# A change to a kernel

A Trainium2 kernel in raw Bass. Each change is traced through the code before it is run; then its result is given, and at the end why.

## The inputs

From the reference program:

~~~python
D_MODEL = 1024
BATCH = 1
SEQ = 256
DEPTH = 2
D_MIX = 2 * D_MODEL
SSD_WIDTH = D_MIX // 2
SSD_HEAD_DIM = 64
SSD_HEADS = SSD_WIDTH // SSD_HEAD_DIM
SSD_GROUPS = 2
SSD_STATE = 64
SSD_CONV = 4
SSD_CHUNK = 128
D_XBC = SSD_WIDTH + 2 * SSD_GROUPS * SSD_STATE
D_SSD_IN = SSD_WIDTH + D_XBC + SSD_HEADS
MLSTM_WIDTH = D_MIX // 4
MLSTM_HEAD_DIM = 128
MLSTM_HEADS = MLSTM_WIDTH // MLSTM_HEAD_DIM
MLSTM_CONV = 4
MLSTM_CHUNK = 128
D_MLSTM_IN = 2 * MLSTM_WIDTH + 2 * MLSTM_HEADS
RWKV_WIDTH = D_MIX // 4
RWKV_HEAD_DIM = 64
RWKV_HEADS = RWKV_WIDTH // RWKV_HEAD_DIM
RWKV_DECAY_RANK = 64
RWKV_AAA_RANK = 64
RWKV_GATE_RANK = 128
D_RWKV_IN = 3 * RWKV_WIDTH + RWKV_DECAY_RANK + RWKV_AAA_RANK + RWKV_GATE_RANK
D_IN = D_SSD_IN + D_MLSTM_IN + D_RWKV_IN
D_FF = 2816
FFN_HALF = 0.5
EPS = 1e-6
RWKV_GN_EPS = 64e-5
_first_inputs = first_inputs
_narrow_inputs = first_inputs
DEPTH_2 = 1
ATTN_WIDTH = D_MODEL // 2
CONV_WIDTH = D_MODEL - ATTN_WIDTH
HEAD_DIM = 64
CONV_K = 3
def setup_inputs(seed=0):
    out = dict(first_inputs(seed))
    for name, value in second_inputs(seed + 1).items():
        if name != "x":
            out[name + "_2"] = value
    return out
def setup_inputs(seed=0):
    import zlib
    import numpy as np
    out = dict(_drawn_inputs(seed))
    spreads = {}
    factors = {}
    for name, (base, spread) in spreads.items():
        noise = np.random.default_rng([zlib.crc32(name.encode()), seed]).standard_normal(out[name].shape)
        drawn = base * np.exp(spread * noise) if base else spread * noise
        out[name] = jnp.asarray(drawn.astype(out[name].dtype))
    for name, factor in factors.items():
        out[name] = (out[name] * factor).astype(out[name].dtype)
    return out
~~~

## The kernel

This version passes the check below. Parts that the changes do not touch are left out, as marked.

~~~python
from contextlib import ExitStack
import numpy as np
import concourse.bass as bass
from concourse import mybir
F32 = mybir.dt.float32
I32 = mybir.dt.int32
F32R = mybir.dt.float32r
ALU = mybir.AluOpType
ACT = mybir.ActivationFunctionType
AX = mybir.AxisListType
T = 256
D = 1024
KT = D // 128
FF = 2816
NF = FF // 128
# ... lines 16 to 24 left out
def columns(spec):
    at, out = 0, {}
# ... lines 27 to 36 left out
LC, LN = columns(LAYER_SPEC)
# ... lines 38 to 67 left out
IN_TILES = ([RW0 + 128 * i for i in range(14)] + [ML0 + 128 * i for i in range(4)] + [2048, 2176]
# ... lines 69 to 72 left out
        self.sem, self.n, self.at = sem, 0, {}
    def up(self, *event):
        self.n += 1
        if event:
            self.at[event] = self.n
        return self.sem, 1
    def on(self, *event):
        return self.sem, self.at[event] if Signal.known else 1
    def last(self):
        return self.sem, self.n
    def clear(self):
        self.n, self.at = 0, {}
class Blank:
    def wait_ge(self, sem, n):
        return self
    def then_inc(self, sem, n):
        return self
    def matmul(self, *a, **k):
        return self
    def transpose(self, *a, **k):
        return self
    def activation(self, *a, **k):
        return self
    def tensor_tensor(self, *a, **k):
        return self
    def tensor_scalar(self, *a, **k):
        return self
    def scalar_tensor_tensor(self, *a, **k):
        return self
# ... lines 102 to 115 left out
        self.do, self.passed = engine, {}
    def wait_ge(self, sem, n):
        if n > self.passed.get(id(sem), 0):
            self.passed[id(sem)] = n
            self.do.wait_ge(sem, n)
# ... lines 121 to 123 left out
        before = len(out)
# ... lines 125 to 186 left out
def hybrid_kernel(nc, xin, wst, lp, sp2, cst, out):
    ctx = ExitStack()
    with ctx:
        def sb(name, shape, dt=F32):
            return ctx.enter_context(nc.sbuf_tensor(name, shape, dt))
        def sem(name):
            return ctx.enter_context(nc.semaphore(name))
        signals = []
        def sig(name):
            signals.append(Signal(sem(name)))
            return signals[-1]
        in_act, in_dve, in_pool = sig("in_act"), sig("in_dve"), sig("in_pool")
        w_act, w_dve, w_pool = sig("w_act"), sig("w_dve"), sig("w_pool")
        f_pe, f_act, f_dve, f_pool = sig("f_pe"), sig("f_act"), sig("f_dve"), sig("f_pool")
        p_pe, p_act, p_dve, p_pool = sig("p_pe"), sig("p_act"), sig("p_dve"), sig("p_pool")
        s_pe, s_act, s_dve, s_pool = sig("s_pe"), sig("s_act"), sig("s_dve"), sig("s_pool")
        r_pe, r_act, r_dve, r_pool = sig("r_pe"), sig("r_act"), sig("r_dve"), sig("r_pool")
        l_pe, l_act, l_dve = ([sig(f"l_{n}{j}") for j in range(4)] for n in ("pe", "act", "dve"))
# ... lines 205 to 217 stand in the diff
        LP = sb("LP", [128, LN])
        SP2 = sb("SP2", [128, SN])
        C = sb("C", [128, CN])
        TT2 = sb("TT2", [128, 3, T])
        SM = sb("SM", [128, 192])
        SQ = sb("SQ", [128, 2, T])
        ACC = sb("ACC", [128, T])
        MOD = sb("MOD", [128, 72])
        KP = sb("KP", [128, 64])
        with ExitStack() as part_a:
            def sa(name, shape, dt=F32):
                return part_a.enter_context(nc.sbuf_tensor(name, shape, dt))
# ... lines 230 to 242 left out
            UP = sa("UP", [128, 3, T + 1])
            XC = sa("XC", [128, 12, T])
            RW = sa("RW", [128, 8 * T])
            Y = sa("Y", [128, 16, T])
        with ExitStack() as part_d:
            def sr(name, shape):
                return part_d.enter_context(nc.sbuf_tensor(name, shape, F32R))
            for i, q in enumerate((LATE, RV, ML, XP, YV, GG, MS, AD, BC)):
                sr(f"skip{i}", list(q.shape))
            XEr, BIGr, _, XMr, _, XCr = (sr(n, list(q.shape)) for n, q in (
                ("XEr", XE), ("BIGr", BIG), ("skip9", COL), ("XMr", XM), ("skip10", UP), ("XCr", XC)))
        with ExitStack() as part_b:
            def sf(name, shape, dt=F32):
# ... lines 256 to 270 stand in the diff
            RV2 = sf("RV2", [128, 3072])
            XP2 = sf("XP2", [128, 3, T + 2])
            MS2 = sf("MS2", [128, 2048])
            Y2 = sf("Y2", [128, 8, T])
# ... lines 275 to 280 left out
        def lpc(name, i=0, p=slice(0, 128)):
            return LP[p, LC[name] + i:LC[name] + i + 1]
# ... lines 283 to 288 stand in the diff
        place = {key: i for i, key in enumerate(plan)}
        splits = [i for i, (name, l, what) in enumerate(plan) if in_parts(name, what)]
        turn = {i: q for q, i in enumerate(splits)}
        slot, first_of = [], 0
        for q, i in enumerate(splits):
            if plan[i][0] == "w_out" and plan[i][2][1] == 0:
                first_of = q
            slot.append((q - first_of) % AHEAD)
# ... lines 297 to 303 left out
        def turn_of(name, l, what):
            return turn[place[name, l, what]]
# ... lines 306 to 359 left out
        def three(e, o, q, cols, xh, xl, first, last):
            s = slot[q]
# ... lines 362 to 367 stand in the diff
            e.wait_ge(*signal.last())
            e.do.tensor_scalar(y.bitcast(I32), v.bitcast(I32), -0.5, 1597463007.0, ALU.mult, ALU.add).then_inc(*signal.up())
# ... lines 370 to 428 left out
        def x_low_on(f, k):
# ... lines 430 to 433 left out
            return o_dve.on("xnl", f // 2, k) if f in (1, 3) else f_dve.on("xnl", f - 1, k)
        def pe_ffn(e, f):
            gu, dn, l = ffn_names(f)
# ... lines 437 to 456 stand in the diff
                    e.wait_ge(*sums_on(f)[1])
                    e.wait_ge(s_c, 16)
                    if f == 2:
                        e.wait_ge(*f_dve.on("add", f - 1, 6))
                    pe_rstd_sums(e, f_pe, ("sums", f), bank[6], [(ACC[:, :], SQ[:, 1, :])])
                if f < 4 and j == 1:
                    e.wait_ge(*f_dve.on("rstd", f))
                    if f == 2:
# ... lines 465 to 474 stand in the diff
                    for k in range(11):
# ... lines 476 to 483 stand in the diff
        def act_ffn(e, f):
            gu, dn, l = ffn_names(f)
            for j in range(NF):
                act_high(e, turn_of(gu, l, ("pair", j)) + AHEAD)
                if f < 4 and j == 1:
                    e.wait_ge(*f_pe.on("rows", f))
                    e.do.activation(ACC[:, :], bank[7][:, 0:T], ACT.Copy).then_inc(*f_act.up("rstd", f))
                if f == 4:
                    if j >= 2:
                        e.wait_ge(*f_dve.on("conv", j - 2))
                    else:
                        e.wait_ge(*f_dve.on("pads"))
# ... lines 496 to 501 stand in the diff
                    act_hidden(e, f, j - 2)
            act_tanh(e, f, NF - 1)
            act_hidden(e, f, NF - 2)
            act_hidden(e, f, NF - 1)
            for n in range(KT):
                for h in range(2):
                    if h == 1:
                        src = X2 if f == 4 else X
                        e.wait_ge(*f_dve.on("add", f, n))
# ... lines 511 to 513 left out
                        if f == 3:
                            if n >= 2:
                                e.wait_ge(*f_pool.on("sum2", n - 2))
                            e.do.activation(FA[:, n % 2, :], X[:, n, :], ACT.Square, scale=spc("fn", n)).then_inc(*f_act.up("sq2", n))
                        elif f < 3:
                            if f == 1:
                                e.wait_ge(*landed_lp(1))
                            e.do.activation(XNH[:, n, :], X[:, n, :], ACT.Copy, scale=lpc("n1" if f == 1 else "nm", n)).then_inc(*f_act.up("xnh", f, n))
                    q = turn_of(dn, l, ("rows", n, h)) + AHEAD
                    act_high(e, q)
        def act_tanh(e, f, j):
            if f == 4:
# ... lines 526 to 543 stand in the diff
            e.wait_ge(*f_dve.last())
            if f == 4:
                e.do.tensor_tensor(hs, hs, g, ALU.mult).then_inc(*f_dve.up("h", f, j))
            else:
                e.do.scalar_tensor_tensor(hs, g, 0.5, hs, ALU.mult, ALU.mult).then_inc(*f_dve.up("h", f, j))
        def dve_conv(e, j):
            q = FP[:, 2 * (j % 2):2 * (j % 2) + 2, :]
            e.wait_ge(*f_act.on("taken", 4, j))
# ... lines 552 to 555 left out
            for d, ch, a, event in ((FA[:, j % 2, :], 22 + j, 1, "conv_g"), (HT[:, j % 3, :], j, 0, "conv")):
                e.do.tensor_scalar(d, q[:, a, 2:T + 2], spc("fw", 88 + ch), spc("fb", ch), ALU.mult, ALU.add).then_inc(*f_dve.up())
                e.wait_ge(*f_dve.last())
                e.do.scalar_tensor_tensor(d, q[:, a, 0:T], spc("fw", ch), d, ALU.mult, ALU.add).then_inc(*f_dve.up())
                e.wait_ge(*f_dve.last())
                e.do.scalar_tensor_tensor(d, q[:, a, 1:T + 1], spc("fw", 44 + ch), d, ALU.mult, ALU.add).then_inc(*f_dve.up(event, j))
        def dve_ffn(e, f):
            gu, dn, l = ffn_names(f)
            if f == 4:
                e.wait_ge(*b_act.on("xnh2", 0))
                e.do.memset(FP[:, :, 0:2], 0.0).then_inc(*f_dve.up("pads"))
                e.wait_ge(*f_dve.last())
# ... lines 568 to 580 stand in the diff
                    dve_gated(e, f, j - 1)
            dve_gated(e, f, NF - 1)
            for n in range(KT):
# ... lines 584 to 595 stand in the diff
                                                   ALU.mult, ALU.subtract).then_inc(*f_dve.up("xnl", f, n))
                    q = turn_of(dn, l, ("rows", n, h)) + AHEAD
                    dve_low(e, q)
        def pool_hidden(e, f, j):
            e.wait_ge(*f_act.on("hh", f, j))
            e.do.tensor_tensor(HL[:, j, :], HT[:, j % 3, :], HH[:, j, :].bitcast(F32), ALU.subtract).then_inc(*f_pool.up("hl", f, j))
        def pool_ffn(e, f):
            gu, dn, l = ffn_names(f)
# ... lines 604 to 639 left out
        def tile_bank(i):
            return bank[2 + i % 4] if i < 14 else bank[i % 2]
# ... lines 642 to 653 left out
        def pe_proj(e, l):
            f = 2 * l
            for i in range(43):
                n, s, b = i // 2, i % 2, tile_bank(i)
# ... lines 658 to 666 stand in the diff
                            e.wait_ge(*p_act.on("first", l, i - 2))
                            if ada_at(i - 2) is not None:
                                e.wait_ge(*p_dve.on("ada", l, ada_at(i - 2)))
                        if n < EARLY:
                            e.wait_ge(*low_on(turn_of("w_in", l, ("two", n))))
                        else:
                            e.wait_ge(*landed(place["w_in", l, ("two", n)]))
                            e.wait_ge(*p_dve.on("normed", l, 4))
                    if i < 40:
                        for kt in range(4 * half, 4 * half + 4):
                            at = slice(kt * 256 + s * 128, kt * 256 + s * 128 + 128)
# ... lines 678 to 684 stand in the diff
                        if half:
                            m.then_inc(*p_pe.up("tile", l, i))
# ... lines 687 to 697 stand in the diff
                        if i >= 40:
                            e.wait_ge(*p_act.on("first", l, 38))
                            e.wait_ge(*p_dve.on("ada", l, n - 1))
# ... lines 701 to 703 left out
                        m.then_inc(*p_pe.up("ada", l, n))
                    yield
        def act_proj(e, l):
            for i in range(43):
                yield
                if split_at(i):
                    act_high(e, turn_of("w_in", l, ("two", i // 2)) + AHEAD)
                if i == 1:
                    e.wait_ge(*p_pe.on("rows", l))
                    e.do.activation(ACC[:, :], bank[1][:, 0:T], ACT.Copy).then_inc(*p_act.up("rstd", l))
# ... lines 714 to 719 stand in the diff
                        e.wait_ge(*p_pe.on("ada", l, ada_at(i)))
                if is_conv(i):
                    e.wait_ge(*p_dve.on("start", l))
                    if i >= 18:
                        e.wait_ge(*p_dve.on("xpads", l))
                    if i >= 21:
                        e.wait_ge(*p_dve.on("second", l, i - 3))
                    e.do.activation(padded(i)[:, 3:T + 3], tile_bank(i)[:, 0:T], ACT.Copy).then_inc(*p_act.up("first", l, i))
                if is_gate(i):
                    e.do.activation(Y[:, i - 28, :], tile_bank(i)[:, 0:T], ACT.Copy, scale=0.5).then_inc(*p_act.up())
                    e.wait_ge(*p_dve.on("fourth" if i < 31 else "second", l, i - 3))
# ... lines 731 to 739 stand in the diff
                e.wait_ge(*p_pool.on("sub", l, i))
                e.do.scalar_tensor_tensor(o, o, lpc("mu", i), UP[:, i % 3, 1:T + 1], ALU.mult, ALU.add).then_inc(*p_dve.up("second", l, i))
            elif i < 28:
# ... lines 743 to 745 left out
                e.wait_ge(*p_act.on("first", l, i))
                e.do.tensor_scalar(o, q[:, 3:T + 3], lpc(wn, 3 * nt + wb), lpc(bn, wb), ALU.mult, ALU.add).then_inc(*p_dve.up())
# ... lines 748 to 755 left out
                    e.do.scalar_tensor_tensor(Y[:, o, :], q, 1.0, Y[:, o, :], ALU.add, ALU.mult).then_inc(*p_dve.up("second", l, i))
                else:
                    e.do.tensor_scalar(Y[:, o, :], q, 0.5, 0.5, ALU.mult, ALU.add).then_inc(*p_dve.up("second", l, i))
# ... lines 759 to 804 left out
        def pool_proj(e, l):
            for step in range(86):
# ... lines 807 to 821 left out
                if 8 <= n < 20:
                    at = place["w_ada_2", 0, ("two", 12 * l + n - 8)]
# ... lines 824 to 835 left out
        up = UP[:, :, :].rearrange("p n t -> p (n t)")
# ... lines 837 to 841 left out
        hs = XC[:, 8:12, :]
        def colv(c, i):
            return COL[:, c * 192 + i * 64:c * 192 + i * 64 + 64]
# ... lines 845 to 851 stand in the diff
                    m = e.do.matmul(o, LP[:, at:at + 64], XN[:, kt, :], start=kt == 0, stop=kt == KT - 1)
            m.then_inc(*s_pe.up("gates", l))
# ... lines 854 to 856 left out
            e.wait_ge(*s_act.on("li", l))
# ... lines 858 to 920 left out
        def act_scan(e, l):
# ... lines 922 to 935 left out
            for h in range(4):
# ... lines 937 to 962 left out
                e.do.activation(den, b[:, 256:512], ACT.Abs).then_inc(*s_act.up("den", l, h))
# ... lines 964 to 967 left out
            e.do.activation(hs, Y[:, 8:12, :], ACT.Square).then_inc(*s_act.up("sq", l))
            yield
            yield
            yield
            for h in range(4):
                e.wait_ge(*s_dve.on("normed", l, h))
                e.do.activation(XCr[:, 8 + h, :], Y[:, 8 + h, :], ACT.Copy).then_inc(*s_act.up("yh", l, 8 + h))
            yield
        def dve_scan(e, l):
            b = bank[6]
            yield
# ... lines 979 to 981 left out
            e.wait_ge(*s_act.on("ex", l))
# ... lines 983 to 1059 left out
            dve_rsqrt(e, s_dve, b[:, 0:8], 8, 1.0 / 128, EPS, 104, ("rstd", l))
            yield
            for h in range(4):
                o = Y[:, 8 + h, :]
                e.wait_ge(*s_pe.on("rstd rows", l, h // 2))
                e.do.scalar_tensor_tensor(o, o, lpc("mn", h), b[:, h % 2 * T:h % 2 * T + T], ALU.mult, ALU.mult).then_inc(*s_dve.up("normed", l, h))
# ... lines 1066 to 1077 stand in the diff
            e.do.tensor_tensor(yl, Y[:, k, :], yh.bitcast(F32), ALU.subtract).then_inc(*signal.up("yl", l, k))
        def pool_y_low(e, high, signal, l, k):
            yh, yl = y_parts(k)
            e.wait_ge(*high.on("yh", l, k))
            e.do.tensor_tensor(yl, Y[:, k, :], yh.bitcast(F32), ALU.subtract).then_inc(*signal.up("yl", l, k))
# ... lines 1083 to 1098 left out
        def pe_rwkv(e, l):
# ... lines 1100 to 1110 left out
            for j in range(4):
                e.wait_ge(*r_act.on("lora", l, j))
                at = LC["gup"] + 128 * j
# ... lines 1114 to 1208 left out
                e.do.tensor_scalar(kn[:, j, :], k_[:, j, :], lpc("kk", j), None, ALU.mult).then_inc(*r_dve.up("kn", l, j))
# ... lines 1210 to 1277 left out
        def pe_lane(e, l, j):
# ... lines 1279 to 1281 left out
            for c in range(2):
# ... lines 1283 to 1325 left out
                for i in range(2):
                    at = c * 512 + (2 * j + i) * 64
# ... lines 1328 to 1351 left out
                for i in range(2):
# ... lines 1353 to 1355 left out
                    at = c * 512 + h * 64
# ... lines 1357 to 1399 left out
                e.do.tensor_tensor(h2(XT), idv, h2(b[:, 0:256]), ALU.subtract).then_inc(*dve.up("X", l, c, 0))
# ... lines 1401 to 1408 left out
                    e.do.tensor_tensor(XX[:, 0:w], XX[:, 0:w], b[:, 0:w], ALU.subtract).then_inc(*dve.up("X", l, c, lev))
# ... lines 1410 to 1490 left out
        pair_bank = (bank[7], bank[0])
# ... lines 1492 to 1498 stand in the diff
                    if g > c:
                        e.wait_ge(*d_pe.last())
# ... lines 1501 to 1697 left out
        def dve_ahead(e, l):
            for n in range(3):
                if n == 0:
                    for j in range(4):
                        e.wait_ge(*l_pe[j].on("Y", l, 1))
                    e.wait_ge(*s_pe.on("rstd rows", l, 1))
# ... lines 1704 to 1706 left out
        def pe_out_part(e, l, n, i0, i1):
            q = out_turn(l, n)
# ... lines 1709 to 1716 stand in the diff
            for n in range(2):
                e.wait_ge(*low_on(out_turn(l, n)))
                e.wait_ge(*(d_dve.on("normed", l, 7) if n == 0 else p_act.on("first", l, 39)))
# ... lines 1720 to 1725 left out
        def act_out(e, l):
            for n in range(KT):
                e.wait_ge(*o_dve.on("add", l, n))
                if n >= 2:
                    e.wait_ge(*o_pool.on("sum", l, n - 2))
                e.do.activation(SQ[:, n % 2, :], X[:, n, :], ACT.Square).then_inc(*o_act.up("sq", l, n))
                e.do.activation(XNH[:, n, :], X[:, n, :], ACT.Copy, scale=lpc("n2", n)).then_inc(*o_act.up("xnh", l, n))
                act_high(e, out_turn(l, n) + AHEAD)
# ... lines 1734 to 1739 stand in the diff
                    *o_dve.up("xnl", l, n))
                dve_low(e, out_turn(l, n) + AHEAD)
# ... lines 1742 to 1794 left out
        def act_begin2(e):
            for k in range(KT):
                e.wait_ge(*b_dve.on("h", k))
                e.do.activation(XNH[:, k, :], TT2[:, k % 3, :], ACT.Copy).then_inc(*b_act.up("xnh", k))
        def pool_begin2(e):
            for k in range(KT):
                e.wait_ge(*b_act.on("xnh", k))
                e.do.tensor_tensor(XNL[:, k, :], TT2[:, k % 3, :], XNH[:, k, :].bitcast(F32), ALU.subtract).then_inc(*b_pool.up("xnl", k))
        qf, kf = (BIG2[:, 1024 * i:1024 * i + 1024].rearrange("p (n t) -> p n t", t=T) for i in range(2))
        uf, cf, bf = (BIG2[:, 2048 + 1024 * i:3072 + 1024 * i].rearrange("p (n t) -> p n t", t=T) for i in range(3))
        vK = BIG2[:, 5120:6144].rearrange("p (c n) -> p c n", c=2)
# ... lines 1806 to 1819 stand in the diff
                    if n in (4, 5):
                        c, ws = slice(s * 128, s * 128 + 128), slice(k * 256, k * 256 + 256)
                        e.do.matmul(b[:, 0:256], XNH[:, k, c], WH[:, slot[q], ws], start=k == 0, stop=False)
                        e.do.matmul(b[:, 0:256], XNL[:, k, c], WH[:, slot[q], ws], start=False, stop=False)
# ... lines 1824 to 1830 stand in the diff
                yield
        def act_project2(e):
            for i in range(24):
                n, s, b = i // 2, i % 2, bank[i % 2]
                yield
                if s:
                    act_high(e, turn_of("w_in_2", 0, ("two", n)) + AHEAD)
                e.wait_ge(*q_pe.on("tile", i))
                if n in (4, 5):
# ... lines 1840 to 1852 stand in the diff
                yield
                if i % 2:
                    pool_low_part(e, turn_of("w_in_2", 0, ("two", i // 2)) + AHEAD)
# ... lines 1856 to 1859 left out
        def pe_attend(e, j):
            sx, pt, mx, su = attend_views(j)
# ... lines 1862 to 1868 stand in the diff
                yield
                yield
# ... lines 1871 to 1922 left out
        def dve_conv2(e):
            for j in range(4):
# ... lines 1925 to 1935 left out
                e.wait_ge(*c_dve.last())
                e.do.tensor_tensor(o, o, bf[:, j, :], ALU.mult).then_inc(*c_dve.up("y", j))
# ... lines 1938 to 1946 stand in the diff
            e.wait_ge(*b_dve.on("x2", KT - 1))
# ... lines 1948 to 1957 left out
        def act_norm2(e, i):
# ... lines 1959 to 1967 left out
            for n in range(4):
                yh, yl = y2_parts(4 * i + n)
# ... lines 1970 to 1972 left out
        def y2_low(e, signal, i, n):
            yh, yl = y2_parts(4 * i + n)
            e.wait_ge(*n_act[i].on("yh", n))
            e.do.tensor_tensor(yl, Y2[:, 4 * i + n, :], yh.bitcast(F32), ALU.subtract).then_inc(*signal.up("yl", n))
# ... lines 1977 to 1993 left out
            yield
# ... lines 1995 to 2011 stand in the diff
            for m in range(KT):
                if m == 6:
                    e.wait_ge(*low_on(turn_of("w_out_2", 0, ("two", 3))))
                if m >= 6:
                    e.wait_ge(*b_dve.on("add", m - 6))
                pe_out2_part(e, m, 4 if m < 6 else 0, KT)
        def act_out2(e):
            for m in range(KT):
                e.wait_ge(*b_dve.on("add", m))
                if m >= 2:
                    e.wait_ge(*b_pool.on("sum", m - 2))
                e.do.activation(SQ[:, m % 2, :], X2[:, m, :], ACT.Square).then_inc(*b_act.up("sq", m))
                if m % 2:
                    act_high(e, turn_of("w_out_2", 0, ("two", m // 2)) + AHEAD)
# ... lines 2026 to 2031 stand in the diff
                    dve_low(e, turn_of("w_out_2", 0, ("two", m // 2)) + AHEAD)
        def pool_out2(e):
            for m in range(KT):
                e.wait_ge(*b_act.on("sq", m))
                pool_sum(e, b_pool, m, ("sum", m))
                if m % 2:
                    pool_low_part(e, turn_of("w_out_2", 0, ("two", m // 2)) + AHEAD)
# ... lines 2039 to 2210 left out
def lay_weights(w):
    plan = blocks()
    out = np.zeros((len(plan), 128, SLOT), np.float32)
    for i, (name, l, what) in enumerate(plan):
# ... lines 2215 to 2225 left out
        else:
            n = what[1]
            if name == "w_in":
                cols = [IN_TILES[2 * n], IN_TILES[2 * n + 1]]
            else:
                cols = [256 * n, 256 * n + 128]
# ... lines 2232 to 2284 left out
    def put(name, v, at=0):
# ... lines 2286 to 2321 left out
~~~

## The check

Each version is built for the chip and then run in the instruction-level simulator with its race detector on. The run must end, and the outputs must be finite and agree with the reference within bounds. A version can fail by a data race, a semaphore race, a deadlock, NaN or inf, wrong values, a read of memory that it has not written, or a refusal by the build. The simulator fills memory that was never written with NaN and refuses most reads of bytes that still belong to an earlier tile. The race detector takes semaphore waits and drains, with what follows from them, as order. Queue order serves between TensorE's matmuls and transposes, except in the row-tile case below; on another engine it does not order a compute instruction's write after an earlier compute instruction's read, whatever the distance. It also counts as data races, when nothing orders them, two engines on one PSUM bank and 32-partition quadrant, reads included; two matmuls from different row tiles of one tiling mode into one bank and quadrant; and two Pool instructions in which different Q7 cores both read or both write the same 16 partitions, the cores being counted from each operand's start partition. A wait on an engine's compute instruction covers its earlier compute instructions. Most reads of SBUF or PSUM bytes last written under another tensor's name are refused, padding included.

## Change 1, to the kernel above

~~~diff
--- before.py
+++ after.py
@@ -205,13 +205,14 @@
         d_pe, d_act, d_dve, d_pool = sig("d_pe"), sig("d_act"), sig("d_dve"), sig("d_pool")
         o_pe, o_act, o_dve, o_pool = sig("o_pe"), sig("o_act"), sig("o_dve"), sig("o_pool")
         b_pe, b_act, b_dve, b_pool = sig("b_pe"), sig("b_act"), sig("b_dve"), sig("b_pool")
-        q_pe, q_act = sig("q_pe"), sig("q_act")
+        q_pe, q_act, q_dve = sig("q_pe"), sig("q_act"), sig("q_dve")
         a_pe, a_act, a_dve = ([sig(f"a_{n}{j}") for j in range(4)] for n in ("pe", "act", "dve"))
         n_pe, n_act, n_dve, n_pool = ([sig(f"n_{n}{j}") for j in range(2)] for n in ("pe", "act", "dve", "pool"))
         c_dve, m_act, m_dve = sig("c_dve"), sig("m_act"), sig("m_dve")
         s_c, s_c2, s_x, s_v, s_lp, s_sp, s_out = (sem(n) for n in ("s_c", "s_c2", "s_x", "s_v", "s_lp", "s_sp", "s_out"))
         s_slot = [sem(f"s_slot{i}") for i in range(NSLOT)]
-        bank = [ctx.enter_context(nc.psum_tensor(f"bank{i}", [128, 512], F32)) for i in range(8)]
+        PS = ctx.enter_context(nc.psum_tensor("PS", [128, 8, 512], F32))
+        bank = [PS[:, i, :] for i in range(8)]
         ring = sb("ring", [128, NSLOT, SLOT])
         X = sb("X", [128, KT, T])
         XN = sb("XN", [128, KT, T])
@@ -256,15 +257,14 @@
                 return part_b.enter_context(nc.sbuf_tensor(name, shape, dt))
             WH = sf("WH", [128, AHEAD, SLOT], F32R)
             WL = sf("WL", [128, AHEAD, SLOT], F32R)
-            XNH = sf("XNH", [128, KT, T], F32R)
-            XNL = sf("XNL", [128, KT, T], F32R)
+            XNP = sf("XNP", [128, KT, 2, T], F32R)
             with ExitStack() as part_c:
-                HT = part_c.enter_context(nc.sbuf_tensor("HT", [128, 3, T], F32))
+                GU = part_c.enter_context(nc.sbuf_tensor("GU", [128, 3, 2, T], F32))
+                TH = part_c.enter_context(nc.sbuf_tensor("TH", [128, 2, 2, T], F32))
                 GT = part_c.enter_context(nc.sbuf_tensor("GT", [128, 2, T], F32))
                 FP = part_c.enter_context(nc.sbuf_tensor("FP", [128, 4, T + 2], F32))
                 FA = part_c.enter_context(nc.sbuf_tensor("FA", [128, 4, T], F32))
-                HH = part_c.enter_context(nc.sbuf_tensor("HH", [128, NF, T], F32R))
-                HL = part_c.enter_context(nc.sbuf_tensor("HL", [128, NF, T], F32R))
+                HP = part_c.enter_context(nc.sbuf_tensor("HP", [128, NF, 2, T], F32R))
             with ExitStack() as part_e:
                 BIG2r = part_e.enter_context(nc.sbuf_tensor("BIG2r", [128, 24 * T], F32R))
             BIG2 = sf("BIG2", [128, 24 * T])
@@ -283,6 +283,9 @@
         def spc(name, i=0):
             return SP2[:, SC[name] + i:SC[name] + i + 1]
         X2 = XN
+        XNH, XNL, HH, HL, HT = XNP[:, :, 0, :], XNP[:, :, 1, :], HP[:, :, 0, :], HP[:, :, 1, :], GU[:, :, 1, :]
+        def both(x):
+            return x.rearrange("p s t -> p (s t)")
         sh1, sc1, gt1, sh2, sc2, gt2 = (MOD[:, 8 * i:8 * i + 8] for i in range(6))
         g1, g2 = MOD[:, 56:64], MOD[:, 64:72]
         plan = blocks()
@@ -362,6 +365,10 @@
             e.do.matmul(o, WH[:, s, cols], xh, start=first, stop=False)
             e.do.matmul(o, WH[:, s, cols], xl, start=False, stop=False)
             return e.do.matmul(o, WL[:, s, cols], xh, start=False, stop=last)
+        def wide(e, o, q, cols, x, first, last):
+            s = slot[q]
+            e.do.matmul(o, WH[:, s, cols], x, start=first, stop=False)
+            return e.do.matmul(o[:, 0:T], WL[:, s, cols], x[:, 0:T], start=False, stop=last)
         def dve_rsqrt(e, signal, src, n, scale, bias, at, event, floor=False):
             v, y, t = (SM[:, at + i * n:at + i * n + n] for i in range(3))
             e.do.tensor_scalar(v, src, scale, bias, ALU.mult, ALU.max if floor else ALU.add).then_inc(*signal.up(*event, "read"))
@@ -437,20 +444,27 @@
             for j in range(NF):
                 q, b = turn_of(gu, l, ("pair", j)), bank[j % 6]
                 e.wait_ge(*low_on(q))
-                if j >= 6:
-                    e.wait_ge(*(f_act.on("taken", f, j - 6) if f == 4 else f_dve.on("taken", f, j - 6)))
+                if f < 4 and j >= 4:
+                    e.wait_ge(*f_dve.on("taken", f, j - 4))
+                elif j >= 6:
+                    e.wait_ge(*f_act.on("taken", f, j - 6))
                 elif f in (1, 3):
-                    e.wait_ge(*o_dve.on("add", f // 2, j))
+                    e.wait_ge(*o_dve.on("add", f // 2, 2 * j + 1))
                 elif f == 2:
-                    e.wait_ge(*f_dve.on("add", f - 1, j))
+                    e.wait_ge(*f_dve.on("add", f - 1, (2 * j + 5) % 8))
                 elif f == 4:
                     e.wait_ge(*b_dve.on("add", j + 6 if j < 2 else j))
+                if f < 4 and j == 3:
+                    e.wait_ge(*f_act.on("rstd", f))
                 for h in range(2):
                     for k in range(KT):
                         if j + h == 0:
                             e.wait_ge(*x_low_on(f, k))
                         at = k * 256 + h * 128
-                        m = three(e, b[:, h * T:h * T + T], q, slice(at, at + 128), XNH[:, k, :], XNL[:, k, :], k == 0, k == KT - 1)
+                        if f == 4:
+                            m = three(e, b[:, h * T:h * T + T], q, slice(at, at + 128), XNH[:, k, :], XNL[:, k, :], k == 0, k == KT - 1)
+                        else:
+                            m = wide(e, bank[2 * (j % 4) + h], q, slice(at, at + 128), both(XNP[:, k, :, :]), k == 0, k == KT - 1)
                 m.then_inc(*f_pe.up("gu", f, j))
                 if f < 4 and j == 0:
                     e.wait_ge(*sums_on(f)[0])
@@ -465,10 +479,10 @@
                         e.wait_ge(*f_dve.on("add", f - 1, 7))
                     pe_rows(e, f_pe, ("rows", f), bank[7], row)
             for n in range(KT):
-                b = bank[n]
-                last = 18 + n if n < 4 else 12 + n
-                if n < 6:
-                    e.wait_ge(*(f_act.on("taken", f, last) if f == 4 else f_dve.on("taken", f, last)))
+                if f < 4:
+                    e.wait_ge(*f_dve.on("taken", f, 18 + n // 2))
+                elif n >= 2:
+                    e.wait_ge(*f_act.on("taken", f, 16 + n if n < 6 else 10 + n))
                 for h in range(2):
                     q = turn_of(dn, l, ("rows", n, h))
                     e.wait_ge(*low_on(q))
@@ -476,8 +490,10 @@
                         kk = 11 * h + k
                         if n == 0:
                             e.wait_ge(*f_pool.on("hl", f, kk))
-                        m = three(e, b[:, 0:T], q, slice(k * 128, k * 128 + 128), HH[:, kk, :], HL[:, kk, :], kk == 0, kk == NF - 1)
+                        m = wide(e, down_bank(f, n), q, slice(k * 128, k * 128 + 128), both(HP[:, kk, :, :]), kk == 0, kk == NF - 1)
                     m.then_inc(*f_pe.up("dn", f, n, h))
+        def down_bank(f, n):
+            return bank[(n + (6 if f == 4 else 4)) % 8]
         def act_hidden(e, f, j):
             e.wait_ge(*f_dve.on("h", f, j))
             e.do.activation(HH[:, j, :], HT[:, j % 3, :], ACT.Copy).then_inc(*f_act.up("hh", f, j))
@@ -496,6 +512,12 @@
                     e.wait_ge(*f_pe.on("gu", f, j))
                     e.do.activation(FP[:, 2 * (j % 2):2 * (j % 2) + 2, 2:T + 2], bank[j % 6][:, :].rearrange("p (a t) -> p a t", a=2),
                                  ACT.Copy).then_inc(*f_act.up("taken", f, j))
+                else:
+                    e.wait_ge(*f_pe.on("gu", f, j))
+                    if j >= 2:
+                        e.wait_ge(*f_dve.on("taken", f, j - 2))
+                    at = 2 * (j % 4)
+                    e.do.activation(TH[:, j % 2, :, :], PS[:, at:at + 2, T:2 * T], ACT.Copy).then_inc(*f_act.up("second", f, j))
                 if j >= 1:
                     act_tanh(e, f, j - 1)
                 if j >= 2:
@@ -526,18 +548,21 @@
                 e.wait_ge(*f_dve.on("conv_g", j))
                 e.do.activation(FA[:, 2 + j % 2, :], FA[:, j % 2, :], ACT.Tanh).then_inc(*f_act.up("tanh", f, j))
             else:
-                e.wait_ge(*f_dve.on("taken", f, j))
-                e.do.activation(GT[:, j % 2, :], TT2[:, j % 3, :], ACT.Tanh, scale=0.5).then_inc(*f_act.up("tanh", f, j))
+                e.wait_ge(*f_dve.on("scaled", f, j))
+                e.do.activation(GT[:, j % 2, :], GU[:, j % 3, 0, :], ACT.Tanh, scale=0.5).then_inc(*f_act.up("tanh", f, j))
         def dve_taken(e, f, j):
-            g, hs, b = TT2[:, j % 3, :], HT[:, j % 3, :], bank[j % 6]
-            e.wait_ge(*f_pe.on("gu", f, j))
-            e.wait_ge(*f_act.on("rstd", f))
+            at = 2 * (j % 4)
+            e.wait_ge(*f_act.on("second", f, j))
             if j >= 3:
                 e.wait_ge(*f_pool.on("hl", f, j - 3))
-            e.do.tensor_tensor(g, b[:, 0:T], ACC[:, :], ALU.mult).then_inc(*f_dve.up())
-            e.do.tensor_tensor(hs, b[:, T:2 * T], ACC[:, :], ALU.mult).then_inc(*f_dve.up("taken", f, j))
+            e.do.tensor_tensor(GU[:, j % 3, :, :], PS[:, at:at + 2, 0:T], TH[:, j % 2, :, :], ALU.add).then_inc(*f_dve.up("taken", f, j))
+        def dve_scaled(e, f, j):
+            e.wait_ge(*f_act.on("rstd", f))
+            e.wait_ge(*f_dve.on("taken", f, j))
+            gu = GU[:, j % 3, :, :]
+            e.do.tensor_tensor(gu, gu, ACC[:, :].unsqueeze(1).to_broadcast([128, 2, T]), ALU.mult).then_inc(*f_dve.up("scaled", f, j))
         def dve_gated(e, f, j):
-            g, hs = (FA[:, j % 2, :] if f == 4 else TT2[:, j % 3, :]), HT[:, j % 3, :]
+            g, hs = (FA[:, j % 2, :] if f == 4 else GU[:, j % 3, 0, :]), HT[:, j % 3, :]
             u = FA[:, 2 + j % 2, :] if f == 4 else GT[:, j % 2, :]
             e.wait_ge(*f_act.on("tanh", f, j))
             e.do.scalar_tensor_tensor(g, u, 1.0, g, ALU.add, ALU.mult).then_inc(*f_dve.up())
@@ -568,13 +593,15 @@
             for j in range(NF):
                 dve_low(e, turn_of(gu, l, ("pair", j)) + AHEAD)
                 if f < 4 and j == 0:
+                    dve_taken(e, f, 0)
                     e.wait_ge(*f_pe.on("sums", f))
                     dve_rsqrt(e, f_dve, bank[6][:, 0:2], 2, 1.0 / D, EPS, 0, ("rstd", f))
                     continue
-                if f < 4 and j == 1:
-                    dve_taken(e, f, 0)
                 if f < 4:
                     dve_taken(e, f, j)
+                    if j == 1:
+                        dve_scaled(e, f, 0)
+                    dve_scaled(e, f, j)
                 else:
                     dve_conv(e, j)
                 if j >= 1:
@@ -584,12 +611,10 @@
                 for h in range(2):
                     if h == 1:
                         e.wait_ge(*f_pe.on("dn", f, n, 1))
-                        if f == 4:
-                            e.do.scalar_tensor_tensor(X2[:, n, :], bank[n][:, 0:T], gt2[:, n:n + 1], X2[:, n, :], ALU.mult,
-                                                   ALU.add).then_inc(*f_dve.up("add", f, n))
-                        else:
-                            e.do.scalar_tensor_tensor(X[:, n, :], bank[n][:, 0:T], 0.5, X[:, n, :], ALU.mult,
-                                                   ALU.add).then_inc(*f_dve.up("add", f, n))
+                        xt, by, b = (X2[:, n, :], gt2[:, n:n + 1], down_bank(f, n)) if f == 4 else (X[:, n, :], 0.5, down_bank(f, n))
+                        e.do.scalar_tensor_tensor(xt, b[:, T:2 * T], by, xt, ALU.mult, ALU.add).then_inc(*f_dve.up())
+                        e.wait_ge(*f_dve.last())
+                        e.do.scalar_tensor_tensor(xt, b[:, 0:T], by, xt, ALU.mult, ALU.add).then_inc(*f_dve.up("add", f, n))
                         if f < 3:
                             e.wait_ge(*f_act.on("xnh", f, n))
                             e.do.scalar_tensor_tensor(XNL[:, n, :], X[:, n, :], lpc("n1" if f == 1 else "nm", n), XNH[:, n, :].bitcast(F32),
@@ -658,9 +683,9 @@
                 for half in range(2):
                     if i < 40 and half == 0:
                         if i < 4:
-                            e.wait_ge(*f_dve.on("add", f, 2 + i))
+                            e.wait_ge(*f_dve.on("add", f, (6 + i) % 8))
                         elif i < 14:
-                            e.wait_ge(*p_dve.on("first", l, i - 4))
+                            e.wait_ge(*p_dve.on("taken", l, i - 4))
                         elif i < 16:
                             e.wait_ge(*p_act.on("rstd", l))
                         else:
@@ -678,7 +703,7 @@
                             if n < EARLY:
                                 if i == 0:
                                     e.wait_ge(*f_dve.on("xnl", f, kt))
-                                m = three(e, b[:, 0:T], turn_of("w_in", l, ("two", n)), at, XNH[:, kt, :], XNL[:, kt, :], kt == 0, kt == KT - 1)
+                                m = wide(e, b, turn_of("w_in", l, ("two", n)), at, both(XNP[:, kt, :, :]), kt == 0, kt == KT - 1)
                             else:
                                 wt = ring[:, place["w_in", l, ("two", n)] % NSLOT, :]
                                 m = e.do.matmul(b[:, 0:T], wt[:, at], XN[:, kt, :], start=kt == 0, stop=kt == KT - 1)
@@ -687,11 +712,11 @@
                     if half and i == 0:
                         e.wait_ge(*f_pool.on("sum", f, KT - 2))
                         e.wait_ge(*f_act.on("sq", f, KT - 1))
-                        e.wait_ge(*f_dve.on("add", f, 0))
+                        e.wait_ge(*f_dve.on("add", f, 4))
                         pe_rstd_sums(e, p_pe, ("sums", l), bank[0], [(ACC[:, :], SQ[:, 1, :])])
                     if half and i == 1:
                         e.wait_ge(*p_dve.on("rstd", l))
-                        e.wait_ge(*f_dve.on("add", f, 1))
+                        e.wait_ge(*f_dve.on("add", f, 5))
                         pe_rows(e, p_pe, ("rows", l), bank[1], row)
                     if half and ada_at(i) is not None:
                         n = ada_at(i)
@@ -714,6 +739,11 @@
                 if is_conv(i - 2):
                     e.wait_ge(*p_dve.on("second", l, i - 2))
                     e.do.activation(TT2[:, (i - 2) % 3, :], conved(channel(i - 2)), ACT.Tanh).then_inc(*p_act.up("third", l, i - 2))
+                if i < 14:
+                    e.wait_ge(*p_pe.on("tile", l, i))
+                    if i >= 3:
+                        e.wait_ge(*p_dve.on("taken", l, i - 3))
+                    e.do.activation(TT2[:, i % 3, :], tile_bank(i)[:, T:2 * T], ACT.Copy).then_inc(*p_act.up("second", l, i))
                 if is_conv(i) or is_gate(i):
                     e.wait_ge(*p_pe.on("tile", l, i))
                     if ada_at(i) is not None:
@@ -731,9 +761,12 @@
                     e.do.activation(TT2[:, i % 3, :], tile_bank(i)[:, 0:T], ACT.Tanh, scale=0.5).then_inc(*p_act.up("first", l, i))
                 yield
         def dve_first(e, l, i):
-            e.wait_ge(*p_pe.on("tile", l, i))
+            q = UP[:, i % 3, 1:T + 1]
+            e.wait_ge(*p_act.on("second", l, i))
+            e.do.tensor_tensor(q, tile_bank(i)[:, 0:T], TT2[:, i % 3, :], ALU.add).then_inc(*p_dve.up("taken", l, i))
             e.wait_ge(*p_act.on("rstd", l))
-            e.do.tensor_tensor(UP[:, i % 3, 1:T + 1], tile_bank(i)[:, 0:T], ACC[:, :], ALU.mult).then_inc(*p_dve.up("first", l, i))
+            e.wait_ge(*p_dve.last())
+            e.do.tensor_tensor(q, q, ACC[:, :], ALU.mult).then_inc(*p_dve.up("first", l, i))
         def dve_second(e, l, i):
             if i < 14:
                 o = us[:, i, :]
@@ -845,7 +878,7 @@
         def pe_scan(e, l):
             b = bank[6]
             e.wait_ge(*p_dve.on("normed", l, 4))
-            e.wait_ge(*f_dve.on("add", 2 * l, 6))
+            e.wait_ge(*f_dve.on("add", 2 * l, 2))
             for name, o in (("wdf", b[0:64, 0:T]), ("wig", b[0:64, T:2 * T])):
                 for kt in range(KT):
                     at = LC[name] + kt * 64
@@ -1066,12 +1099,19 @@
                 if h % 2:
                     dve_y_low(e, s_act, s_dve, l, 8 + h)
             yield
+        def y_pair(k):
+            if k < 4:
+                return XEr[:, 2 * T * k:2 * T * k + 2 * T]
+            if k < 8:
+                return both(XCr[:, 2 * k - 8:2 * k - 6, :])
+            if k < 10:
+                return both(XCr[:, 2 * k - 8:2 * k - 6, :])
+            if k < 12:
+                return both(XMr[:, :, :])[:, 2 * T * (k - 10):2 * T * (k - 9)]
+            return BIGr[:, T * (2 * k - 16):T * (2 * k - 14)]
         def y_parts(k):
-            if k < 8:
-                return XEr[:, k * T:k * T + T], XCr[:, k, :]
-            if k < 12:
-                return XCr[:, k, :], XMr[:, k - 8, 0:T]
-            return BIGr[:, T * (k - 4):T * (k - 3)], BIGr[:, T * k:T * (k + 1)]
+            pair = y_pair(k)
+            return pair[:, 0:T], pair[:, T:2 * T]
         def dve_y_low(e, high, signal, l, k):
             yh, yl = y_parts(k)
             e.wait_ge(*high.on("yh", l, k))
@@ -1492,7 +1532,7 @@
         def pe_ssd(e, l):
             b = bank[7]
             e.wait_ge(*p_dve.on("fourth", l, 19))
-            e.wait_ge(*f_dve.on("add", 2 * l, 7))
+            e.wait_ge(*f_dve.on("add", 2 * l, 3))
             for g in range(2):
                 for c in range(2):
                     s, pg, o = c * 128, slice(64 * g, 64 * g + 64), (2 * c + g) * 128
@@ -1709,8 +1749,7 @@
             for i in range(i0, i1):
                 k = OUT_ORDER[i]
                 e.wait_ge(*y_on(l, k))
-                yh, yl = y_parts(k)
-                m = three(e, bank[n][:, 0:T], q, slice(k * 128, k * 128 + 128), yh, yl, i == 0, i == 15)
+                m = wide(e, bank[n], q, slice(k * 128, k * 128 + 128), y_pair(k), i == 0, i == 15)
             if i1 == 16:
                 m.then_inc(*o_pe.up(l, n))
         def pe_out(e, l):
@@ -1734,6 +1773,8 @@
         def dve_out(e, l):
             for n in range(KT):
                 e.wait_ge(*o_pe.on(l, n))
+                e.do.tensor_tensor(X[:, n, :], bank[n][:, T:2 * T], X[:, n, :], ALU.add).then_inc(*o_dve.up())
+                e.wait_ge(*o_dve.last())
                 e.do.tensor_tensor(X[:, n, :], bank[n][:, 0:T], X[:, n, :], ALU.add).then_inc(*o_dve.up("add", l, n))
                 e.wait_ge(*o_act.on("xnh", l, n))
                 e.do.scalar_tensor_tensor(XNL[:, n, :], X[:, n, :], lpc("n2", n), XNH[:, n, :].bitcast(F32), ALU.mult, ALU.subtract).then_inc(
@@ -1806,14 +1847,16 @@
         dest = [(qf, 0.125), (kf, 1.0), None, (uf, 1.0), (cf, 1.0), (bf, 1.0)]
         al = C[:, CC["al"]:CC["al"] + 384]
         def dest_on(d, j):
-            return q_act.on("tile", 4 * d + j)
+            return q_dve.on("tile", 4 * d + j)
+        def taken2(i):
+            return (q_act if 8 <= i < 12 else q_dve).on("tile", i)
         def pe_project2(e):
             for i in range(24):
                 n, s, b = i // 2, i % 2, bank[i % 2]
                 q = turn_of("w_in_2", 0, ("two", n))
                 if s == 0:
                     e.wait_ge(*low_on(q))
-                e.wait_ge(*(q_act.on("tile", i - 2) if i >= 2 else f_dve.on("add", 3, i)))
+                e.wait_ge(*(taken2(i - 2) if i >= 2 else f_dve.on("add", 3, i + 4)))
                 for k in range(KT):
                     if i == 0:
                         e.wait_ge(*b_pool.on("xnl", k))
@@ -1824,7 +1867,7 @@
                         m = e.do.matmul(b[:, 0:256], XNH[:, k, c], WL[:, slot[q], ws], start=False, stop=k == KT - 1)
                     else:
                         at = k * 256 + s * 128
-                        m = three(e, b[:, 0:T], q, slice(at, at + 128), XNH[:, k, :], XNL[:, k, :], k == 0, k == KT - 1)
+                        m = wide(e, b, q, slice(at, at + 128), both(XNP[:, k, :, :]), k == 0, k == KT - 1)
                     if k == 3:
                         yield
                 m.then_inc(*q_pe.up("tile", i))
@@ -1840,13 +1883,18 @@
                     e.do.activation(vK[:, s, (n - 4) * 256:(n - 4) * 256 + 256], b[:, 0:256], ACT.Copy).then_inc(*q_act.up("tile", i))
                 else:
                     d, f = dest[n // 2]
-                    e.do.activation(d[:, i % 4, :], b[:, 0:T], ACT.Copy, scale=f).then_inc(*q_act.up("tile", i))
+                    e.do.activation(d[:, i % 4, :], b[:, T:2 * T], ACT.Copy, scale=f).then_inc(*q_act.up("tile", i))
                 yield
         def dve_project2(e):
             for i in range(24):
                 yield
                 if i % 2:
                     dve_low(e, turn_of("w_in_2", 0, ("two", i // 2)) + AHEAD)
+                if not 8 <= i < 12:
+                    d, f = dest[i // 4]
+                    o = d[:, i % 4, :]
+                    e.wait_ge(*q_act.on("tile", i))
+                    e.do.scalar_tensor_tensor(o, bank[i % 2][:, 0:T], f, o, ALU.mult, ALU.add).then_inc(*q_dve.up("tile", i))
                 yield
         def pool_project2(e):
             for i in range(24):
@@ -1862,7 +1910,7 @@
             b, pe, act, dve = bank[2 + j], a_pe[j], a_act[j], a_dve[j]
             for i in range(2):
                 h, pp = 2 * j + i, slice(64 * i, 64 * i + 64)
-                e.wait_ge(*(act.on("y", 0) if i else f_dve.on("add", 3, 2 + j)))
+                e.wait_ge(*(act.on("y", 0) if i else f_dve.on("add", 3, (6 + j) % 8)))
                 e.wait_ge(*dest_on(1, j))
                 e.do.matmul(b[:, 0:128], qf[pp, j, 0:128], kf[pp, j, 0:128], start=True, stop=True)
                 e.do.matmul(b[:, 128:384], qf[pp, j, 128:256], kf[pp, j, 0:256], start=True, stop=True).then_inc(*pe.up("s", i))
@@ -1938,9 +1986,10 @@
                 yield
         def norm_squares(i):
             return MS2[:, 1024 * i:1024 * i + 1024]
+        def y2_pair(k):
+            return BIG2r[:, 2 * T * k:2 * T * k + 2 * T]
         def y2_parts(k):
-            i, n = k // 4, k % 4
-            return (BIG2r[:, T * (8 * i + 4 * p + n):T * (8 * i + 4 * p + n) + T] for p in range(2))
+            return (y2_pair(k)[:, p * T:p * T + T] for p in range(2))
         def pe_norm2(e, i):
             b, sq = bank[6 + i], norm_squares(i)
             e.wait_ge(*n_act[i].on("sq"))
@@ -1995,17 +2044,16 @@
         def pe_out2_part(e, m, k0, k1):
             q = turn_of("w_out_2", 0, ("two", m // 2))
             for k in range(k0, k1):
-                yh, yl = y2_parts(k)
                 e.wait_ge(*(n_dve if k % 2 else n_pool)[k // 4].on("yl", k % 4))
                 at = k * 256 + m % 2 * 128
-                t = three(e, bank[m % 6][:, 0:T], q, slice(at, at + 128), yh, yl, k == 0, k == KT - 1)
+                t = wide(e, bank[m % 6], q, slice(at, at + 128), y2_pair(k), k == 0, k == KT - 1)
             if k1 == KT:
                 t.then_inc(*b_pe.up("out", m))
         def pe_out2_first(e):
             for m in range(6):
                 if m % 2 == 0:
                     e.wait_ge(*low_on(turn_of("w_out_2", 0, ("two", m // 2))))
-                e.wait_ge(*(q_act.on("tile", 22 + m) if m < 2 else a_act[m - 2].on("y", 1)))
+                e.wait_ge(*(q_dve.on("tile", 22 + m) if m < 2 else a_act[m - 2].on("y", 1)))
                 pe_out2_part(e, m, 0, 4)
                 yield
         def pe_out2(e):
@@ -2026,6 +2074,8 @@
         def dve_out2(e):
             for m in range(KT):
                 e.wait_ge(*b_pe.on("out", m))
+                e.do.scalar_tensor_tensor(X2[:, m, :], bank[m % 6][:, T:2 * T], gt1[:, m:m + 1], X2[:, m, :], ALU.mult, ALU.add).then_inc(*b_dve.up())
+                e.wait_ge(*b_dve.last())
                 e.do.scalar_tensor_tensor(X2[:, m, :], bank[m % 6][:, 0:T], gt1[:, m:m + 1], X2[:, m, :], ALU.mult, ALU.add).then_inc(
                     *b_dve.up("add", m))
                 if m % 2:
~~~

### Trace

1. The hunks, in the diff's order.
- Signals and PSUM: adds `q_dve`; one `PS` [128,8,512] replaces eight bank tensors.
- Part_b/part_c: `XNP` and `HP` interleave high and low; `GU`, `TH` are new and `HT` becomes `GU[:, :, 1, :]`.
- `wide`: one 512-column matmul with WH, one 256-column matmul with WL.
- `pe_ffn`, `down_bank`: gate/up for f<4 in banks 2*(j%4)+h; down in (n+4)%8 or (n+6)%8.
- `act_ffn`, `act_tanh`, `dve_taken`, `dve_scaled`, `dve_gated`, `dve_ffn`: the halves are summed through `TH`.
- `pe_proj`, `act_proj`, `dve_first`: the same through TT2 and UP; bank waits renumbered there and in `pe_scan`, `pe_ssd`.
- `y_pair`, `y_parts`: new placement of the mixer's y halves; `pe_out_part`, `dve_out` follow.
- `project2`, `attend`, `y2_pair`, `out2`: the same scheme, with `q_dve`.

2. `wide`: `start=first` covers columns 0:512, so the later WL matmul adds to 0:256 where the bits are set. The output is 512 fp32, exactly one 2 KiB bank, which the Trainium skill's PSUM page allows as a maximum. The matmul that carries `stop` writes only columns 0:T; that page says `last_mm` has no observable effect on hardware. The sum is hi·hi + WL·hi in 0:T and hi·lo in T:2T, as in `three`.

3. FFN banks for f<4. j=0 takes banks 0,1; j=3 takes 6,7; j=4 waits `taken` 0. Is bank 6 or 7 still holding sums or rows at j=3? PE waits `f_act.on("rstd", f)`, the bank 7 copy, and has already waited `f_dve.on("rstd", f)` at j=1 for bank 6. Both are free.
Down: n=0 is bank 4, last used by j=18 (18%4=2): `18 + n // 2` gives 18. n=2 is bank 6, j=19. n=6 is bank 2, j=21. For f=4, n=2 is bank 0, last j=18, and 16+2=18; n=6 is bank 4, j=16, and 10+6=16. All agree.

4. Renumbered waits after down. Bank 2 was n=6, bank 3 n=7, bank 4 n=0, bank 5 n=1: `(6 + i) % 8` gives 6,7,0,1. Bank 0 is n=4, bank 1 n=5, bank 6 n=2, bank 7 n=3, matching 4, 5, 2, 3. For f=2, `(2*j+5) % 8` gives 5,7,1,3, whose banks are 1,3,5,7. `pe_attend` uses bank 2+j with (6+j)%8. Consistent.

5. Does the FFN hand-off deadlock? ACT at j: `second` j needs gu j and `taken` j-2, then tanh j-1 needs `scaled` j-1, then hidden j-2. DVE at j: `taken` j needs `second` j and hl j-3, then `scaled`, then gated j-1. At j=0 DVE runs `taken` 0 before rsqrt, and ACT supplies `second` 0 before its j=1 wait on rows. At j=1 ACT copies ACC after PE's rows, which need only DVE's j=0. At j=21 the same lags hold. No cycle.

6. Slot reuse in the FFN. `TH[j%2]` is rewritten after `taken` j-2. `GU[j%3]` is rewritten after hl j-3, which follows hh j-3 and h j-3, so tanh and gated of j-3 are done. The own-engine read-after-write from `taken` to `scaled` has `e.wait_ge(*f_dve.on("taken", f, j))`. `GU` mixes one PSUM input with one SBUF input, which is legal on VectorE. Part_c grows by 3072 + 4096 bytes; the total cannot be formed from printed lines.

7. Projection. ACT copies T:2T into `TT2[i%3]` after `taken` i-3; DVE adds into UP, waits `p_dve.last()`, then scales. PE reuses bank 2+i%4 after `taken` i-4, which follows ACT's read too. The order of `dve_first` and `dve_second` is in left-out lines, so UP's reuse is not judged.

8. `y_pair` numbers. k=0..3: XEr 0..8T. k=4..7: XCr rows 0..7. k=8: XCr rows 8,9. k=9: XCr rows 10,11. k=10,11: XMr flat 0:512 and 512:1024. k=12..15: BIGr 8T..16T. No two pairs overlap.
Does each writer of a high half use the new places? The scan's writer is printed and outside every hunk:
`e.do.activation(XCr[:, 8 + h, :], Y[:, 8 + h, :], ACT.Copy).then_inc(*s_act.up("yh", l, 8 + h))`.
It writes rows 8, 9, 10, 11 for k=8, 9, 10, 11. The old `y_parts` returned `XCr[:, k, :]` for those k, so it matched then. Now only k=8 matches.

9. Followed through. `y_parts(8)` gives yh = row 8 and yl = row 9. The low pass for k=8 waits on `high.on("yh", l, k)` for k=8, that is ACT's h=0 copy, then writes row 9. ACT's h=1 copy waits only `s_dve.on("normed", l, 1)` and also writes row 9. Nothing orders it against the low pass. The printed DVE line `if h % 2: dve_y_low(e, s_act, s_dve, l, 8 + h)` takes k=9 and 11, so k=8 falls to another stream; its call is left out, but its body is printed, and `pe_out_part` waits on all sixteen k.
For k=9, DVE waits "yh" 9 (the copy into row 9), then reads row 10 and writes row 11; ACT's h=2 and h=3 copies into those rows wait for `normed` 2 and 3, which DVE issues after this low pass. Of these, the h=1 copy and the k=8 low pass on row 9 are an unordered pair across two engines.

10. k=10 and 11: yh is now in XMr, and the scan's copy does not write XMr. The low pass reads bytes last written as XM, a refused read. In layer 0 row 10 could also still be XC's when k=9 is read, as `hs = XC[:, 8:12, :]` was squared into it. These come with or after the row 9 conflict.

11. Remaining places. `project2`: ACT writes `d` scaled from T:2T, and DVE adds 0:T after `q_act.on("tile", i)`; `taken2` uses q_act for 8..11 and q_dve elsewhere, and `dest_on` moves to q_dve. `pe_out2_first` waits q_dve 22+m for banks 0,1. `y2_parts` and `y2_pair` agree, and the printed norm2 code takes its places from `y2_parts`. `dve_out`, `dve_out2` and the down adds wait between their two writes. Nothing further.

12. Weighing. The scan's stale row index is reached in layer 0. The earliest conflict is ACT's h=1 copy against the k=8 low pass on XCr row 9; it lacks any ordering wait on every schedule. The XMr read of another name's bytes is as certain but belongs to k=10. The forecast is a data race, with the refused read the nearest alternative and wrong values only behind both.

Verdict before the run: it fails with a data race (chance of passing: 4 in 100).

### Result

The version failed with a data race.

~~~text
RaceCondition: Single-core race (core 0)
WRITE(XCr) without proper synchronization with prior op WRITE(XCr) which is Activation instruction #399, but this WRITE is only synchronized with Activation instructions through #398.
Prior Instruction I-11459 : ACT Activation wait:S[s_dve]>=78 out=[dt.float32r@XCr_set+2304:[[3072, 128], [1, 256]]] in=[dt.float32@Y_set+2304:[[4096, 128], [1, 256]], 0, 1, 0] func=ActivationFunctionType.Copy  update:S[s_act]++1
Current Instruction I-18247 :  PL TensorTensor wait:S[s_act]>=47 out=[dt.float32r@XCr_set+2304:[[3072, 128], [1, 256]]] in=[dt.float32@Y_set+2048:[[4096, 128], [1, 256]], dt.float32@XCr_set+2048:[[3072, 128], [1, 256]]] op=AluOpType.subtract  update:S[s_pool]++1
~~~

## Trying a fix

Steps 8 and 9 found this fault. Offset 2304 is `XCr` row 9: Activation #399 copies k=9 there, and the `PL` subtract for k=8 writes its low half there, synchronized only through #398. The copy must take its place from `y_parts`, as both low passes do.

~~~diff
--- before.py
+++ after.py
@@ -1005,5 +1005,5 @@
             for h in range(4):
                 e.wait_ge(*s_dve.on("normed", l, h))
-                e.do.activation(XCr[:, 8 + h, :], Y[:, 8 + h, :], ACT.Copy).then_inc(*s_act.up("yh", l, 8 + h))
+                e.do.activation(y_parts(8 + h)[0], Y[:, 8 + h, :], ACT.Copy).then_inc(*s_act.up("yh", l, 8 + h))
             yield
         def dve_scan(e, l):
~~~

The high copies now land in `XCr` rows 8 and 10 and in `XMr` at 0 and 512, apart from every low half. Each low pass already waits for its own "yh". The new risk is ACT writing `XMr` after only `s_dve.on("normed", l, h)`, where left-out readers of `XM` might not be covered. The writers of the other y high halves, also left out, may hide the same slip. Both seem less likely than a pass. Chance of passing: 74 in 100.

The patched version passed the check.

The run confirms that the patch cures the fault: the high copies now go where `y_parts` reads them, and the check passes; the version was not run on a chip. No wait was added, and no part of the change or overlap is given up. The forecast left the readers of `XM` and the writers of the other high halves open as left-out lines; the pass answers both for this check only.

## Why change 1 failed

The rule comes from the check: where two engines touch the same bytes and at least one writes them, a semaphore wait or a drain, or what follows from them, must order the two. Before the change the copy of k=9 and the low pass of k=8 needed no such order, since `y_parts` put the high halves of k=8..11 in `XCr` and the low halves in `XMr`. On a chip the overlap would be a real hazard: the Trainium skill's architecture page says so of unsynchronised access to the same memory.

The trace in hindsight. The forecast was right, and steps 8 and 9 decided it. Step 9's inference that k=8's low pass runs on another stream, its call being left out, is settled by the message: it is Pool.

Step 5 is false in "which need only DVE's j=0": for f=2 PE's rows also wait `f_dve.on("add", f - 1, 7)`. That wait belongs to the previous FFN, so no cycle follows.

The further faults of step 10 were not reported, since the failing run stopped at the first. The patched version lacks them, because each high half of k=8..11 is written where `y_parts` reads it. Step 7 left the reuse of UP open on left-out lines; the patched version passed with that code unchanged.

To carry over. When a change moves the places that a helper such as `y_parts` returns, check each writer and reader that spells out the old address itself, outside the hunks too, and compare its rows with the new map index by index.
